# A change to a kernel

A Trainium2 kernel in Tile for eight cores. Each change is traced through the code before it is run; then its result is given, and at the end why.

## The inputs

From the reference program:

~~~python
D_MODEL = 2048
BATCH = 1
SEQ = 256
DEPTH = 2
W_CONV = D_MODEL // 2
HEAD_DIM = 64
N_Q_HEADS = (D_MODEL // 2) // HEAD_DIM
N_KV_HEADS = N_Q_HEADS // 4
GQA_GROUP = N_Q_HEADS // N_KV_HEADS
W_ATT = N_Q_HEADS * HEAD_DIM
W_KV = N_KV_HEADS * HEAD_DIM
W_MIX = W_CONV + W_ATT
IN_SPLITS = [W_CONV, W_CONV, W_CONV, W_ATT, W_KV, W_KV, W_ATT]
W_IN = sum(IN_SPLITS)
CONV_WIDTH = 31
CONV_PAD = CONV_WIDTH // 2
WINDOW = 128
BLK = 128
NUM_BUCKETS = 32
MAX_DISTANCE = 128
PLE_DIM = 256
EPS = 1e-6
NEG = -1e30
kernel_name = "hybrid_conv_swa_parallel_encoder"
_drawn_inputs = setup_float32
def setup_float32(seed: int = 0) -> dict:
    key = jax.random.key(0)
    ks = jax.random.split(key, 16)
    f32 = jnp.float32
    nrm = lambda k, shp, s: (jax.random.normal(k, shp, f32) * s)
    return {
        "x": nrm(ks[0], (BATCH, SEQ, D_MODEL), 1.0),
        "p": nrm(ks[1], (DEPTH, BATCH, SEQ, PLE_DIM), 1.0),
        "norm_g": 1.0 + nrm(ks[2], (DEPTH, D_MODEL), 0.02),
        "w_in": nrm(ks[3], (DEPTH, D_MODEL, W_IN), D_MODEL ** -0.5),
        "conv_w": nrm(ks[4], (DEPTH, CONV_WIDTH, W_CONV), CONV_WIDTH ** -0.5),
        "conv_b": nrm(ks[5], (DEPTH, W_CONV), 0.02),
        "cln_g": 1.0 + nrm(ks[6], (DEPTH, W_CONV), 0.02),
        "cln_b": nrm(ks[7], (DEPTH, W_CONV), 0.02),
        "sink": nrm(ks[8], (DEPTH, N_Q_HEADS), 0.5),
        "rel_bias": nrm(ks[9], (NUM_BUCKETS, N_Q_HEADS), 0.5),
        "w_out": nrm(ks[10], (DEPTH, W_MIX, D_MODEL), W_MIX ** -0.5),
        "w_pe": nrm(ks[11], (DEPTH, PLE_DIM, D_MODEL), PLE_DIM ** -0.5),
        "pe_g": 1.0 + nrm(ks[12], (DEPTH, D_MODEL), 0.02),
        "w_pg": nrm(ks[13], (DEPTH, D_MODEL, D_MODEL), D_MODEL ** -0.5),
        "final_g": 1.0 + nrm(ks[14], (D_MODEL,), 0.02),
    }
def setup_float32(seed=0):
    import zlib
    import numpy as np
    out = dict(_drawn_inputs(seed))
    spreads = {}
    factors = {'norm_g': 6.237,
     'conv_b': 4.911,
     'cln_g': 8.0,
     'cln_b': 8.0,
     'sink': 8.0,
     'pe_g': 23.48,
     'final_g': 7.728}
    for name, (base, spread) in spreads.items():
        noise = np.random.default_rng([zlib.crc32(name.encode()), seed]).standard_normal(out[name].shape)
        drawn = base * np.exp(spread * noise) if base else spread * noise
        out[name] = __import__('jax').numpy.asarray(drawn.astype(out[name].dtype))
    for name, factor in factors.items():
        out[name] = (out[name] * factor).astype(out[name].dtype)
    return out
def setup_inputs():
    return {k: jnp.asarray(v).astype(jnp.bfloat16) for k, v in setup_float32(0).items()}
~~~

## The kernel

This version passes the check below. Parts that the changes do not touch are left out, as marked.

~~~python
import numpy as np
import concourse.bass as bass
from concourse import mybir
from concourse.replica_groups import get_hbm_peer
BF = mybir.dt.bfloat16
F32 = mybir.dt.float32
FH = mybir.dt.float16
ALU = mybir.AluOpType
ACT = mybir.ActivationFunctionType
AX = mybir.AxisListType
ENG = mybir.EngineType
EPS = 1e-6
TAPS = (25, 24)
NEG = -1e30
SEG_OFF = {"val": 0, "glu": 1024, "z": 2048, "q": 3072, "k": 4096, "v": 4352, "bz": 4608}
SLOT = {"glu": 0, "val": 256, "q": 512, "bz": 768, "z": 1024, "k": 1280, "v": 1344}
def input_shard_spec():
    return {}
def _bucket_table():
    rel = np.arange(512) - 255
    half, max_exact = 16, 8
    ret = (rel > 0).astype(np.int32) * half
    n = np.abs(rel)
    large = max_exact + (np.log(np.maximum(n, 1) / max_exact) / np.log(128 / max_exact)
                         * (half - max_exact)).astype(np.int32)
# ... lines 26 to 32 left out
def kernel(tc, ins, outs):
    with tc.manual_schedule(engines={ENG.PE, ENG.DVE, ENG.Activation, ENG.SP, ENG.Pool}):
        _kernel(tc, ins, outs)
def _kernel(tc, ins, outs):
    nc = tc.nc
    sp = nc.sync
    V, A, P, T = nc.vector, nc.scalar, nc.gpsimd, nc.tensor
    out = outs[0]
    x, p = ins["x"], ins["p"]
    with tc.sbuf_pool(name="sb", bufs=1) as sb, tc.psum_pool(name="ps", bufs=8) as pp, \
            tc.tile_pool(name="dr", bufs=1, space=bass.MemoryType.DRAM) as dr:
        def ps(shape=(128, 512), dtype=F32):
            return pp.tile(list(shape), dtype, name="ps", tag="ps")
        def new(nm, shape, dt=F32, tag=None):
            return sb.tile(list(shape), dt, name=nm, tag=tag or nm)
        pt = new("pt", [128, 4, 256], BF)
        rng = new("rng", [16, 128], BF)
        A.dma_start(out=rng[:], in_=ins["norm_g"][0].rearrange("(k c) -> k c", c=128))
# ... lines 51 to 58 left out
        A.dma_start(out=xh[:, 1, :], in_=x[0, 128:256, bass.ds(aeven * 1024, 1024)])
        L2 = range(2)
        xr1 = [[new(f"xr1_{l}{i}", [128, 256], FH) for i in L2] for l in L2]
        xr2 = [new(f"xr2_{l}", [128, 2, 256], F32) for l in L2]
        xr3 = [new(f"xr3_{l}", [128, 256], FH) for l in L2]
        xr4 = [new(f"xr4_{l}", [128, 256], FH) for l in L2]
        mixA = [[new(f"mixA{l}{t}", [128, 8, 128], FH) for t in L2] for l in L2]
# ... lines 66 to 78 left out
        A.activation(out=warm[:], in_=wz[:, 0:1], func=ACT.Tanh)
# ... lines 80 to 84 left out
        V.tensor_copy(out=idb[:], in_=idf[:])
# ... lines 86 to 90 left out
        def load(out_, in_, depth=None):
            d = sp.dma_start(out=out_, in_=in_)
            if depth and len(chain) >= depth:
                tc.add_manual_dep(d.ins, chain[-depth].ins.name,
                                  mybir.DependencyInfo(mybir.DependencyClass.Sync, mybir.DependencyReason.DATA),
                                  reason="bound the loads queued ahead of an exchange")
            chain.append(d)
        win = [new(f"win{l}", [128, 8, 1408], BF, tag=f"win{l}") for l in L2]
        def load_win(l, seg, parts=1, depth=None, only=None):
            w = 64 if seg in "kv" else 256
            src = ins["w_in"][l].rearrange("(k p) c -> p k c", p=128)
            cs = bass.ds(pair * w + SEG_OFF[seg], w)
            n = 8 // parts
            for i in range(parts) if only is None else [only]:
                if l == 0:
                    s_ = src[:, bass.ds(par * 8 + i * n, n), cs]
                else:
                    s_ = ins["w_in"][l].rearrange("(r j p) c -> p r j c", p=128, j=2)[:, i * n:(i + 1) * n, bass.ds(par, 1), cs]
                    s_ = s_.rearrange("p r j c -> p (r j) c")
                load(win[l][:, i * n:(i + 1) * n, SLOT[seg]:SLOT[seg] + w], s_, depth)
# ... lines 111 to 139 left out
        V.tensor_copy(out=idh[:], in_=idf[:])
        idb2 = new("idb2", [128, 128], BF)
        V.tensor_scalar(out=idb2[:], in0=idf[:], scalar1=0.5, scalar2=None, op0=ALU.mult)
# ... lines 143 to 152 left out
        V.tensor_copy(out=selK[:, 64:128], in_=idb[:, 0:64])
        V.tensor_copy(out=selV[:], in_=idb[:, 64:128])
        with tc.collective(replica_groups=[list(range(8))], shared_outs=shared, sems=39) as cc:
            sems = list(cc.sems)
            def gather(dst, src, repeat="R p f -> S p R f", rearrange=None):
                s = sems.pop(0)
                inc = cc.remote_dma_broadcast_einops(dst[:], src, remote_sem=s, repeat=repeat if not rearrange else None,
                                                     rearrange=rearrange)
                cc.wait_inc(s, inc, acquire=[dst[:]])
            def swap(dst, src):
                s = sems.pop(0)
                for arm in tc.SwitchCoreId([ENG.Pool], n=128):
                    peer = get_hbm_peer(arm.pa)
                    cc.remote_dma(dst[:], src[:], remote_sem=s, pid=peer.peer_pid, routing_id=peer.peer_routing_id,
                                  dma_engine_mask=peer.peer_dma_mask)
                cc.wait_inc(s, 16, acquire=[dst[:]])
            def rsqrt_cols(nm, ssum, n, scale):
                tmp = new(nm + "_t", [128, n])
                V.tensor_scalar(out=tmp[:], in0=ssum, scalar1=scale, scalar2=EPS, op0=ALU.mult, op1=ALU.add)
                dst = new(nm, [128, n])
                P.tensor_tensor(out=dst[:], in0=tmp[:], in1=mhalf[:, 0:n], op=ALU.pow)
                return dst
            def rowcast(bc, src, ident):
                for i in range(src.shape[1]):
                    T.matmul(bc[:, 128 * i:128 * i + 128], lhsT=src[:, i:i + 1].broadcast_to([128, 128]), rhs=ident[:],
                             start=True, stop=True)
            def rowcast2(bc, nm, src):
                hi, lo = new(nm + "_hi", [128, 2], BF), new(nm + "_lo", [128, 2], BF)
                V.tensor_copy(out=hi[:], in_=src)
                V.tensor_tensor(out=lo[:], in0=src, in1=hi[:], op=ALU.subtract)
                for i in L2:
                    for term in (hi, lo):
                        T.matmul(bc[:, 128 * i:128 * i + 128], lhsT=term[:, i:i + 1].broadcast_to([128, 128]), rhs=idb2[:],
                                 start=term is hi, stop=term is lo)
            def fill(dst, n):
                for _ in range(n):
                    T.matmul(dst[:], lhsT=wz[:, 0:128], rhs=wz[:, 0:dst.shape[1]], start=True, stop=True)
# ... lines 190 to 195 left out
            def x_stat(t):
                junk = new(f"junk{t}", [128, 1024], BF, tag="junk")
                return A.activation(out=junk[:], in_=xh[:, t, :], func=ACT.Square, accum_out=xss[:, t:t + 1])
# ... lines 199 to 211 left out
            def load_ccw():
                tp = ps((128, 64), BF)
                T.transpose(tp[:, 0:62], rcw[:], idb[0:62, 0:62])
                V.tensor_copy(out=ccw[:], in_=tp[:, 0:62])
                V.tensor_copy(out=ccwf[:], in_=tp[:, 0:62])
            def build_diag(l):
                d = new(f"diag{l}", [128, 31, 128], BF, tag="diag")
                diag.append(d)
                if l == 1:
                    act_taps(1, 0, 15)
                    return
                for a, b in ((0, 8), (8, 16), (16, 24)):
                    diag_taps(0, a, b)
            def act_taps(l, a, b):
                for k in range(a, b):
                    A.activation(out=diag[l][:, k, :], in_=idb[:], func=ACT.Copy, scale=ccwf[:, 31 * l + k:31 * l + k + 1])
            def diag_taps(l, a, b):
                V.tensor_tensor(out=diag[l][:, a:b, :], in0=idb[:].unsqueeze(1).broadcast_to([128, b - a, 128]),
                                in1=ccw[:, 31 * l + a:31 * l + b].unsqueeze(2).broadcast_to([128, b - a, 128]), op=ALU.mult)
# ... lines 231 to 233 left out
            def load_cols():
                tp = ps((128, 128), BF)
                T.transpose(tp[:], rows[:], idb[:])
                V.tensor_copy(out=cols[:], in_=tp[:, 0:16])
# ... lines 238 to 242 left out
            def side_bias():
                for hh in L2:
                    tp = ps()
                    T.matmul(tp[:], lhsT=rb[:, hh:hh + 1].broadcast_to([33, 128]), rhs=bt[:], start=True, stop=True)
                    ts = new(f"ts{hh}", [128, 512], BF)
                    A.copy(out=ts[:], in_=tp[:])
                    td = dr.tile([128, 512], BF, name=f"td{hh}")
                    tds.append((td, ts))
            def side_store(g):
                gated(lambda: [load(td[:], ts[:]) for td, ts in tds], g)
            def side_read():
                for hh in L2:
                    tt = new(f"toep{hh}", [128, 384], BF)
                    d = tds[hh][0][:]
                    sp.dma_start(out=tt[:], in_=bass.AP(tensor=d.tensor, offset=d.offset + 127, ap=[[511, 128], [1, 384]]))
                    toep.append(tt)
            def load_e():
                load(pt[:], p.rearrange("l b (t p) c -> p (l b t) c", p=128))
                load(wpe[:], ins["w_pe"].rearrange("l (k p) c -> p (l k) c", p=128)[:, :, bass.ds(pid * 256, 256)])
            def load_wo(l_, ks):
                load_sq(wout[l_], ins["w_out"][l_], ks)
            def load_wg(l_, ks):
                load_sq(wpg[l_], ins["w_pg"][l_], ks)
            def load_xo():
                load(xo[:], x[0].rearrange("(t p) c -> p t c", p=128)[:, :, bass.ds(pid * 256, 256)])
            def load_tail():
                sp.dma_start(out=pegr[:], in_=ins["pe_g"][1:2, cs256].broadcast_to([128, 256]))
                sp.dma_start(out=fgr[:], in_=ins["final_g"][cs256].unsqueeze(0).broadcast_to([128, 256]))
            wout = [new("wo0", [128, 16, 256], BF)]
            wpg = [new("wg0", [128, 16, 256], BF)]
            def load_sq(dst, src, order, depth=3):
                for k in order:
                    load(dst[:, k:k + 4, :],
                         src.rearrange("(k p) c -> p k c", p=128)[:, k:k + 4, bass.ds(pid * 256, 256)], depth)
            def gated(fn, inst):
                n = len(chain)
                fn()
                tc.add_manual_dep(chain[n].ins, inst.ins.name,
                                  mybir.DependencyInfo(mybir.DependencyClass.Sync, mybir.DependencyReason.DATA),
                                  reason="keep the DMA queues free for exchanges")
# ... lines 283 to 287 left out
            def load_h():
                tp = ps((128, 512), BF)
                for j in L2:
                    for t in L2:
                        T.transpose(tp[:, 256 * j + 128 * t:256 * j + 128 * t + 128], xo[:, t, 128 * j:128 * j + 128], idb[:])
                A.copy(out=h[:].rearrange("p j c -> p (j c)"), in_=tp[:])
            def e_tr(tp, a, b):
                for i in range(a, b):
                    for t in L2:
                        T.transpose(tp[:, 256 * i + 128 * t:256 * i + 128 * t + 128],
                                    pt[:, 2 * (i // 2) + t, 128 * (i % 2):128 * (i % 2) + 128], idb[:])
# ... lines 299 to 310 left out
            def e_out(ep):
                v3 = [e_[:].rearrange("p (j c) -> p j c", j=2) for e_ in ep]
                A.activation(out=esq[:, 0:2, :], in_=v3[0], func=ACT.Square)
                for t in L2:
                    A.activation(out=esq[:, 2 + t, :], in_=ep[1][:, 256 * t:256 * t + 256], func=ACT.Square,
                                 accum_out=est[:, 2 + t:3 + t])
            def e_copy(ep):
                for i, e_ in enumerate(ep):
                    V.tensor_copy(out=eT[:, 2 * i:2 * i + 2, :], in_=e_[:].rearrange("p (j c) -> p j c", j=2))
            def e_stat(estp):
                for t in L2:
                    for j in L2:
                        T.matmul(estp[:, t:t + 1], lhsT=esq[:, j, 128 * t:128 * t + 128],
                                 rhs=onesb[:], start=j == 0, stop=j == 1)
            def e_send(estp):
                g = V.tensor_copy(out=est[:, 0:2], in_=estp)
                gated(lambda: load_win(1, "glu", 2, 3, 0), g)
                gather(est_all, est[:])
            def e_rstd(c):
                ess, est_ = new(f"ess{c}", [128, 2]), new(f"est_{c}", [128, 2])
                o = slice(2 * c, 2 * c + 2)
                V.tensor_reduce(out=ess[:], in_=est_all[:, :, o].rearrange("p r f -> p f r"), axis=AX.X, op=ALU.add)
                V.tensor_scalar(out=est_[:], in0=ess[:], scalar1=1.0 / 2048, scalar2=EPS, op0=ALU.mult, op1=ALU.add)
                P.tensor_tensor(out=re[:, o], in0=est_[:], in1=mhalf[:, 0:2], op=ALU.pow)
            pegh = new("pegh", [128, 256])
            def e_scale0(ebc):
                for j in L2:
                    V.scalar_tensor_tensor(out=eh[:, j, :], in0=eT[:, j, :], scalar=cols[:, 6 + j:7 + j],
                                           in1=ebc[:], op0=ALU.mult, op1=ALU.mult)
            def e_scale1():
                V.tensor_scalar(out=pegh[:], in0=pegr[:], scalar1=0.5, scalar2=None, op0=ALU.mult)
                for t in L2:
                    V.scalar_tensor_tensor(out=eh[:, 2 + t, :], in0=eT[:, 2 + t, :], scalar=re[:, 2 + t:3 + t],
                                           in1=pegh[:], op0=ALU.mult, op1=ALU.mult)
            rx = None
            for l in L2:
                def rhs(k, t):
                    if l == 0:
                        return hT[:, k, :]
                    return he[t][:, k, :]
                TS = [None] if l == 0 else [0, 1]
                def part(acc, base, o, t):
                    dst = acc[:, base:base + 256] if t is None else acc[:, base + 128 * t:base + 128 * t + 128]
                    for k in range(8):
                        T.matmul(dst, lhsT=win[l][:, k, o:o + 128], rhs=rhs(k, t), start=k == 0, stop=k == 7)
                def pair_part(acc, s):
                    for t in TS:
                        for c in L2:
                            part(acc, 256 * c, SLOT[s] + 128 * c, t)
                def own(acc):
                    return acc[:, bass.ds(vpar * 256, 256)]
                def theirs(acc):
                    return acc[:, bass.ds(apar, 256)]
                def tile_(nm, dt=F32, w=256, tag=None):
                    return new(nm + str(l), [128, w], dt, tag=tag or nm)
                def msum(nm, acc, recv):
                    s_ = tile_(nm + "m")
                    V.tensor_tensor(out=s_[:], in0=acc, in1=recv, op=ALU.add)
                    return s_
                def mscale(nm, s_, dt=F32, scale=None):
                    o = tile_(nm, dt)
                    if scale is None:
                        V.tensor_tensor(out=o[:], in0=s_[:], in1=rh[:], op=ALU.mult)
                    else:
                        V.scalar_tensor_tensor(out=o[:], in0=s_[:], scalar=scale, in1=rh[:], op0=ALU.mult, op1=ALU.mult)
                    return o
# ... lines 377 to 380 left out
                def half_rstd():
                    rbc = ps((128, 256))
                    rowcast2(rbc, f"rx{l}", rx[:, 0:2])
                    A.copy(out=rh[:], in_=rbc[:])
                if l == 0:
# ... lines 386 to 397 left out
                    xs2 = new("xs2", [128, 2])
                    V.tensor_tensor(out=xs2[:], in0=xss[:], in1=xsr[:], op=ALU.add)
                    rx = rsqrt_cols("rx", xs2[:], 2, 1.0 / 2048)
                    g = A.copy(out=st1[1][:], in_=theirs(vl))
                    swap(xr1[l][1], st1[1])
                    side_store(g)
                    load_win(0, "z", 2)
                    side_read()
                    kv, qq_ = ps((128, 256)), ps()
                    part(kv, 0, SLOT["k"], None)
                    half_rstd()
                    A.copy(out=st2[:, 0, :], in_=kv[:])
                    for k in range(8):
                        for c in L2:
                            T.matmul(qq_[:, 256 * c:256 * c + 256], lhsT=win[0][:, k, SLOT["q"] + 128 * c:SLOT["q"] + 128 * c + 128],
                                     rhs=hT[:, k, :], start=k + c == 0, stop=k + c == 8)
                else:
                    for acc, s in ((gl, "glu"), (vl, "val")):
                        for c in L2:
                            part(acc, 256 * c, SLOT[s] + 128 * c, 0)
                        if acc is gl:
                            stat1(1)
                    kv, qq_ = ps((128, 256)), ps()
                    part(kv, 0, SLOT["k"], 0)
                    diag_taps(1, 23, 31)
                    hss = new("hss", [128, 2])
                    V.tensor_reduce(out=hss[:], in_=hst[:].rearrange("p r f -> p f r"), axis=AX.X, op=ALU.add)
                    rx = rsqrt_cols("rx1", hss[:], 2, 1.0 / 2048)
                    for c in L2:
                        part(gl, 256 * c, SLOT["glu"] + 128 * c, 1)
                    A.copy(out=st1[0][:], in_=theirs(gl))
                    swap(xr1[l][0], st1[0])
                    for c in L2:
                        part(vl, 256 * c, SLOT["val"] + 128 * c, 1)
                    g = A.copy(out=st1[1][:], in_=theirs(vl))
                    swap(xr1[l][1], st1[1])
                    w1 = new("w1", [128, 32, 256], BF, tag="win0")
                    wout.append(w1[:, 0:16, :])
                    wpg.append(w1[:, 16:32, :])
                    gated(lambda: load_wo(1, (0, 4)), g)
                    part(kv, 0, SLOT["k"], 1)
                    A.copy(out=st2[:, 0, :], in_=kv[:])
                    half_rstd()
                    for t in L2:
                        for c in L2:
                            part(qq_, 256 * c, SLOT["q"] + 128 * c, t)
                ghm = msum("gh", own(gl), xr1[l][0][:])
                if l == 0:
                    diag_taps(0, 24, 27)
                gh = mscale("gh", ghm)
                vhm = msum("vh", own(vl), xr1[l][1][:])
                gt = tile_("gt")
                A.activation(out=gt[:], in_=gh[:], func=ACT.Tanh)
                gate_w1 = A.copy(out=st2[:, 1, :], in_=theirs(qq_))
                swap(xr2[l], st2)
                vh = mscale("vh", vhm)
                V.scalar_tensor_tensor(out=apad[:, 15:271], in0=gt[:], scalar=1.0, in1=vh[:], op0=ALU.add, op1=ALU.mult)
                if l == 1:
                    gated(lambda: (load_win(1, "bz", 2, 3), load_wo(1, (8, 12)), load_wg(1, (0,))), gate_w1)
                else:
                    gated(lambda: (load_e(), load_win(0, "bz", 2, 3), load_wo(0, (0,)), load_xo()), gate_w1)
                    load_cols()
                    V.tensor_scalar(out=halfg[:], in0=cols[:, 2:6], scalar1=0.5, scalar2=None, op0=ALU.mult)
                    V.tensor_copy(out=sinkf[:], in_=sink[:])
                cb = cols[:, l:l + 1]
                cps = [ps((128, 128)), ps((128, 128))]
                zl = ps()
                if l == 1:
                    for c in L2:
                        part(zl, 256 * c, SLOT["z"] + 128 * c, 0)
                def conv(t, a, b):
                    for k in range(a, b):
                        T.matmul(cps[t][:], lhsT=diag[l][:, k, :],
                                 rhs=apad[:, k + 128 * t:k + 128 * t + 128], start=k == 0, stop=k == 30 and t == 0)
                acc, acc16 = tile_("acc", F32, 128), tile_("acc16", FH, 128)
                def taps(a, b):
                    for k in range(a, b):
                        src, w = apad[:, k + 128:k + 256], ccwf[:, 31 * l + k:31 * l + k + 1]
                        if k == TAPS[l]:
                            V.tensor_scalar(out=acc[:], in0=src, scalar1=w, scalar2=None, op0=ALU.mult)
                        else:
                            V.scalar_tensor_tensor(out=(acc16 if k == 30 else acc)[:], in0=src, scalar=w, in1=acc[:],
                                                   op0=ALU.mult, op1=ALU.add)
                y16, ysq = tile_("y16", FH), tile_("ysq", BF)
                lp = ps((128, 16))
                def y_stats(t):
                    o = slice(128 * t, 128 * t + 128)
                    A.activation(out=y16[:, o], in_=cps[t][:], func=ACT.Identity, bias=cb)
                    A.activation(out=ysq[:, o], in_=cps[t][:], func=ACT.Square, bias=cb)
                def y_mm(t):
                    o = slice(128 * t, 128 * t + 128)
                    T.matmul(lp[:, t:t + 1], lhsT=y16[:, o], rhs=onesk[:], start=True, stop=True)
                    T.matmul(lp[:, 2 + t:3 + t], lhsT=ysq[:, o], rhs=onesk[:], start=True, stop=True)
                conv(0, 0, 31)
                y_stats(0)
                conv(1, 0, 12)
                taps(TAPS[l], TAPS[l] + 4)
                kvbm = msum("kvb", kv[:], xr2[l][:, 0, :])
                qbm = msum("qb", own(qq_), xr2[l][:, 1, :])
                kvb = mscale("kvb", kvbm, FH, 2.0)
                qb_ = mscale("qb", qbm, FH, 0.25)
                taps(TAPS[l] + 4, 31)
                kp, vp = ps((128, 256)), ps((128, 128))
                T.matmul(kp[:], lhsT=selK[:], rhs=kvb[:], start=True, stop=True)
                for kb in L2:
                    T.matmul(vp[:, 64 * kb:64 * kb + 64], lhsT=kvb[:, 128 * kb:128 * kb + 128], rhs=selV[:],
                             start=True, stop=True)
                kz, vz = tile_("kz", FH), tile_("vz", FH, 128)
                A.copy(out=kz[:], in_=kp[:])
                A.copy(out=vz[:], in_=vp[:])
                if l == 1:
# ... lines 509 to 514 left out
                def scores(hh):
                    for qq in L2:
                        o = sc[hh][:, 256 * qq:256 * qq + 256]
                        T.matmul(o, lhsT=qb_[64 * hh:64 * hh + 64, 128 * qq:128 * qq + 128],
                                 rhs=(kz if hh else kvb)[64 * hh:64 * hh + 64, :], start=True, stop=True)
                e = new(f"e{l}", [128, 4, 256], FH, tag="e")
                den, nm, es = tile_("den", F32, 4), tile_("nm", F32, 4), tile_("es", F32, 4)
                mx, ns = tile_("mx", F32, 4), tile_("ns", F32, 4)
                sb_ = new(f"sb{l}", [128, 4, 256], F32, tag="scb")
                def rowmax(hh):
                    for qq in L2:
                        i = 2 * hh + qq
                        V.tensor_tensor_reduce(out=sb_[:, i, :], in0=sc[hh][:, 256 * qq:256 * qq + 256],
                                               in1=toep[hh][:, 128 * (1 - qq):128 * (1 - qq) + 256], scale=1.0,
                                               scalar=sinkf[:, 2 * l + hh:2 * l + hh + 1], op0=ALU.add, op1=ALU.max,
                                               accum_out=mx[:, i:i + 1])
                    V.tensor_scalar(out=nm[:, 2 * hh:2 * hh + 2], in0=mx[:, 2 * hh:2 * hh + 2], scalar1=-1.0, scalar2=None,
                                    op0=ALU.mult)
                    V.tensor_scalar(out=ns[:, 2 * hh:2 * hh + 2], in0=mx[:, 2 * hh:2 * hh + 2], scalar1=-1.0,
                                    scalar2=sinkf[:, 2 * l + hh:2 * l + hh + 1], op0=ALU.mult, op1=ALU.add)
                def exps(hh):
                    for qq in L2:
                        i = 2 * hh + qq
                        A.activation(out=e[:, i, :], in_=sb_[:, i, :], func=ACT.Exp,
                                     bias=nm[:, i:i + 1], accum_out=den[:, i:i + 1])
                    if hh:
                        A.activation(out=es[:], in_=ns[:], func=ACT.Exp)
                def send_half(nm_, acc, dst):
                    st = tile_(nm_, FH)
                    g = A.copy(out=st[:], in_=theirs(acc))
                    swap(dst, st)
                    return g
                def silu_b(nm_, hh_, th_):
                    o = tile_(nm_ + "s")
                    V.scalar_tensor_tensor(out=o[:], in0=th_[:], scalar=1.0, in1=hh_[:], op0=ALU.add, op1=ALU.mult)
                    return o
                scores(0)
                if l == 0:
                    ptp = ps((128, 1024), BF)
                    e_tr(ptp, 0, 2)
                y_mm(1)
                lst = tile_("lst", F32, 4)
                gate_lst = V.tensor_copy(out=lst[:], in_=lp[:, 0:4])
                gather(lst_all[l], lst[:])
                rowmax(0)
                if l == 0:
                    gated(lambda: load_wo(0, (4, 8, 12)), gate_lst)
                    e_tr(ptp, 2, 4)
                    A.copy(out=pT[:].rearrange("p i c -> p (i c)"), in_=ptp[:])
                    scores(1)
                    pair_part(zl, "z")
                    exps(0)
                else:
                    for c in L2:
                        part(zl, 256 * c, SLOT["z"] + 128 * c, 1)
                    gated(lambda: load_wg(1, (4, 8)), send_half("st3", zl, xr3[l]))
                    scores(1)
                    exps(0)
                ls, rm = tile_("ls", F32, 4), tile_("rm", FH, 4)
                m2, var, var2 = tile_("m2", F32, 2), tile_("var", F32, 2), tile_("var2", F32, 2)
                V.tensor_reduce(out=ls[:], in_=lst_all[l][:].rearrange("p r f -> p f r"), axis=AX.X, op=ALU.add)
                V.tensor_tensor(out=m2[:], in0=ls[:, 0:2], in1=ls[:, 0:2], op=ALU.mult)
                V.tensor_tensor(out=var[:], in0=ls[:, 2:4], in1=m2[:], op=ALU.subtract)
                V.tensor_scalar(out=var2[:], in0=var[:], scalar1=0.0, scalar2=EPS, op0=ALU.max, op1=ALU.add)
                P.tensor_tensor(out=rm[:, 0:2], in0=var2[:], in1=mhalf[:, 0:2], op=ALU.pow)
                if l == 0:
                    gated(lambda: load_wg(0, (0, 4)), send_half("st3", zl, xr3[l]))
                rowmax(1)
                exps(1)
                V.tensor_tensor(out=rm[:, 2:4], in0=ls[:, 0:2], in1=rm[:, 0:2], op=ALU.mult)
                bl, lbc = ps(), ps()
                bzp = [(c, t) for t in TS for c in L2]
                nb = len(bzp) // 2
                for c, t in bzp[:nb]:
                    part(bl, 256 * c, SLOT["bz"] + 128 * c, t)
                rowcast(lbc, rm, idh)
                for c, t in bzp[nb:]:
                    part(bl, 256 * c, SLOT["bz"] + 128 * c, t)
                t1, t2, th, uh = tile_("t1", tag="ghm"), tile_("t2", tag="vhm"), tile_("lnt", tag="gt"), tile_("uh", tag="gh")
                uz, ya, yb = tile_("uz", tag="vh"), tile_("ya", FH), tile_("yb", FH)
                def ln_a(t, step):
                    o, o2 = slice(128 * t, 128 * t + 128), slice(256 + 128 * t, 384 + 128 * t)
                    if step == 0:
                        V.tensor_tensor(out=t1[:, o], in0=y16[:, o], in1=lbc[:, o], op=ALU.mult)
                    else:
                        V.tensor_tensor(out=t2[:, o], in0=t1[:, o], in1=lbc[:, o2], op=ALU.subtract)
                def ln_act(t):
                    o = slice(128 * t, 128 * t + 128)
                    A.activation(out=th[:, o], in_=t2[:, o], func=ACT.Tanh, scale=halfg[:, l:l + 1], bias=halfg[:, 2 + l:3 + l])
                    if t == 0:
                        A.activation(out=uh[:, o], in_=t2[:, o], func=ACT.Identity, scale=halfg[:, l:l + 1],
                                     bias=halfg[:, 2 + l:3 + l])
                def ln_b(t, step):
                    o = slice(128 * t, 128 * t + 128)
                    if step == 0:
                        V.tensor_tensor(out=uz[:, o], in0=uh[:, o], in1=zs[:, o], op=ALU.mult)
                    else:
                        V.scalar_tensor_tensor(out=ya[:, o], in0=th[:, o], scalar=1.0, in1=uz[:, o], op0=ALU.add, op1=ALU.mult)
                        gather(mixA[l][t], ya[:, o])
                prT = new(f"prT{l}", [128, 2, 512], FH, tag="prT")
                tpe = ps((128, 1024), FH)
                for kb in L2:
                    for i in range(4):
                        T.transpose(tpe[:, 512 * kb + 128 * i:512 * kb + 128 * i + 128], e[:, i, 128 * kb:128 * kb + 128], idh[:])
                zhm = msum("zh", own(zl), xr3[l][:])
                ln_a(0, 0)
                zh = mscale("zh", zhm)
                zt = tile_("zt")
                A.activation(out=zt[:], in_=zh[:], func=ACT.Tanh)
                ln_a(1, 0)
                ln_a(0, 1)
                dt_, rc4 = tile_("dt", F32, 4), tile_("rc4", FH, 4)
                V.tensor_tensor(out=dt_[:], in0=den[:], in1=es[:], op=ALU.add)
                ln_a(1, 1)
                with nc.allow_low_precision(reason="operand of an fp16 product"):
                    V.reciprocal(out=rc4[:], in_=dt_[:])
                g4 = send_half("st4", bl, xr4[l])
                gated(lambda: load_wg(1, (12,)) if l else load_wg(0, (8, 12)), g4)
                ln_act(0)
                zs = silu_b("z", zh, zt)
                V.tensor_copy(out=prT[:, 0, :], in_=tpe[:, 0:512])
                A.copy(out=prT[:, 1, :], in_=tpe[:, 512:1024])
                V.tensor_scalar(out=uh[:, 128:256], in0=t2[:, 128:256], scalar1=halfg[:, l:l + 1],
                                scalar2=halfg[:, 2 + l:3 + l], op0=ALU.mult, op1=ALU.add)
                bhm = msum("bh", own(bl), xr4[l][:])
                ln_b(0, 0)
                bh = mscale("bh", bhm)
                ln_act(1)
                bth = tile_("bt")
                A.activation(out=bth[:], in_=bh[:], func=ACT.Tanh)
                ln_b(0, 1)
                pv, recb = ps((128, 256)), ps((128, 256))
                for hh in L2:
                    for qq in L2:
                        i = 2 * hh + qq
                        T.matmul(recb[64 * hh:64 * hh + 64, 128 * qq:128 * qq + 128],
                                 lhsT=rc4[:, i:i + 1].broadcast_to([128, 64]), rhs=idh[:], start=True, stop=True)
                if l == 0:
                    ep = e_mm()
                else:
                    fill(pv, 4)
                for hh in L2:
                    for kb in L2:
                        T.matmul(pv[64 * hh:64 * hh + 64, :], lhsT=vz[:, 64 * kb:64 * kb + 64],
                                 rhs=prT[:, kb, 256 * hh:256 * hh + 256], start=kb == 0, stop=kb == 1)
                bhr = tile_("bhr", tag="bhm")
                V.tensor_tensor(out=bhr[:], in0=bh[:], in1=recb[:], op=ALU.mult)
                ln_b(1, 0)
                bs = silu_b("b", bhr, bth)
                ln_b(1, 1)
                for t in L2:
                    o = slice(128 * t, 128 * t + 128)
                    gy = V.tensor_tensor(out=yb[:, o], in0=pv[:, o], in1=bs[:, o], op=ALU.mult)
                    gather(mixB[l][t], yb[:, o])
                if l == 0:
                    e_out(ep)
                    load_h()
                    build_diag(1)
                wo = [[ps((128, 128)) for j in L2] for t in L2]
                hm16 = [[new(f"hm16{l}{t}{j}", [128, 128], FH, tag=f"hm16{t}{j}") for j in L2] for t in L2]
                hme = [new(f"hme{l}{t}", [128, 2, 128], F32, tag=f"hme{t}") for t in L2]
                if l == 1:
                    fill(wo[0][0], 18)
                for t in L2:
# ... lines 679 to 683 left out
                    for j in L2:
                        for k in range(8):
                            T.matmul(wo[t][j][:], lhsT=wout[l][:, k, 128 * j:128 * j + 128],
                                     rhs=mixA[l][t][:, k, :], start=k == 0, stop=False)
                for t in L2:
                    o = slice(128 * t, 128 * t + 128)
                    for j in L2:
                        for k in range(8):
                            T.matmul(wo[t][j][:], lhsT=wout[l][:, 8 + k, 128 * j:128 * j + 128],
                                     rhs=mixB[l][t][:, k, :], start=False, stop=k == 7)
                        last = V.tensor_tensor(out=hm16[t][j][:], in0=wo[t][j][:], in1=h[:, j, o], op=ALU.add)
                        gather(hma[l][t][j], hm16[t][j][:])
                        if l == 0 and (t, j) == (0, 0):
                            e_rstd(0)
                if l == 0:
                    gated(lambda: (load_win(1, "glu", 2, 3, 1), load_win(1, "val", 2, 3), load_tail()), last)
                    for t in L2:
                        for j in L2:
                            V.tensor_tensor(out=hme[t][:, j, :], in0=wo[t][j][:],
                                            in1=h[:, j, 128 * t:128 * t + 128], op=ALU.add)
                    e_rstd(1)
                sqs = [new(f"sq{l}{t}", [128, 2, 128], BF, tag=f"sq{t}") for t in L2]
                stp = ps((128, 2))
                def stat_mm(t):
                    for j in L2:
                        T.matmul(stp[:, t:t + 1], lhsT=sqs[t][:, j, :], rhs=onesb[:], start=j == 0, stop=j == 1)
                def stat1(t):
                    stat_mm(t)
                    if t == 1:
                        hs = new("hs", [128, 2])
                        V.tensor_copy(out=hs[:], in_=stp[:])
                        gather(hst, hs[:])
                def gate(t, done):
                    o = slice(128 * t, 128 * t + 128)
                    wgs = [ps((128, 128)), ps((128, 128))]
                    th = new(f"gth{l}{t}", [128, 2, 128], F32, tag=f"gth0{t}")
                    ge = new(f"ge{l}{t}", [128, 2, 128], F32, tag=f"ge0{t}")
                    for j in L2:
                        for r in range(8):
                            T.matmul(wgs[j][:], lhsT=wpg[l][:, 2 * r, 128 * j:128 * j + 128], rhs=hma[l][t][0][:, r, :],
                                     start=r == 0, stop=False)
                    if t == 0:
                        ebc = ps((128, 256))
                        rowcast2(ebc, "re", re[:, 0:2])
                        e_scale0(ebc)
                    for j in L2:
                        for r in range(8):
                            T.matmul(wgs[j][:], lhsT=wpg[l][:, 2 * r + 1, 128 * j:128 * j + 128], rhs=hma[l][t][1][:, r, :],
                                     start=False, stop=r == 7)
                        A.activation(out=th[:, j, :], in_=wgs[j][:], func=ACT.Tanh, scale=0.5)
                    def mul_e(j):
                        V.scalar_tensor_tensor(out=ge[:, j, :], in0=th[:, j, :], scalar=1.0, in1=eh[:, j, o], op0=ALU.add,
                                               op1=ALU.mult)
                    def add_h(j):
                        V.tensor_tensor(out=h[:, j, o], in0=ge[:, j, :], in1=hme[t][:, j, :], op=ALU.add)
                    mul_e(0)
                    add_h(0)
                    mul_e(1)
                    done(t, 0)
                    add_h(1)
                    done(t, 1)
                    A.activation(out=sqs[t][:], in_=h[:, :, o], func=ACT.Square)
                if l == 0:
                    pays = [new(f"pay{t}", [128, 4, 2, 128], FH) for t in L2]
                    def payload(t, j):
                        src = h[:, j:j + 1, 128 * t:128 * t + 128].broadcast_to([128, 4, 128])
                        if j == 0:
                            A.activation(out=pays[t][:, :, j, :], in_=src, func=ACT.Copy, scale=cols[:, 10:11])
                        else:
                            g = V.tensor_scalar(out=pays[t][:, :, j, :], in0=src, scalar1=cols[:, 11:12], scalar2=None,
                                                op0=ALU.mult)
                        if j == 1:
                            gather(he[t], pays[t][:].rearrange("p a j c -> p (a j) c"), rearrange="R p S f -> S p R f")
                            if t == 0:
                                gated(lambda: (load_win(1, "k", 1, 3), load_win(1, "v", 1, 3)), g)
                            else:
                                gated(lambda: (load_win(1, "q", 2, 3), load_win(1, "z", 2, 3)), g)
                    gate(0, payload)
                    gate(1, payload)
                    stat1(0)
                    diag_taps(1, 15, 23)
                    continue
                ots = [new(f"ot{t}", [128, 2048], BF, tag="xg" if t else "xh") for t in L2]
                ht = [new(f"ht{t}", [128, 256]) for t in L2]
                ge = [new(f"get{t}", [128, 256], F32, tag=f"ge0{t}") for t in L2]
                gth = [new(f"gtht{t}", [128, 256], F32, tag=f"gth0{t}") for t in L2]
                fbs = [new(f"fb{t}", [128, 256], FH) for t in L2]
                fs = [new(f"fs{t}", [128, 2]) for t in L2]
                rfs = []
                def residual():
                    for t in L2:
                        tp = ps((128, 256), FH)
                        for j in L2:
                            T.transpose(tp[:, 128 * j:128 * j + 128], hm16[t][j][:], idh[:])
                        V.tensor_tensor(out=hme[t][:].rearrange("p j c -> p (j c)"), in0=tp[:], in1=eh[:, 2 + t, :], op=ALU.add)
                def finish_r(t):
                    fss, tmp, rf = new(f"fss{t}", [128, 1]), new(f"rft{t}", [128, 1]), new(f"rf{t}", [128, 1])
                    V.tensor_reduce(out=fss[:], in_=fst[t][:].rearrange("p r f -> p (r f)"), axis=AX.X, op=ALU.add)
                    yield
                    V.tensor_scalar(out=tmp[:], in0=fss[:], scalar1=1.0 / 2048, scalar2=EPS, op0=ALU.mult, op1=ALU.add)
                    P.tensor_tensor(out=rf[:], in0=tmp[:], in1=mhalf[:, 0:1], op=ALU.pow)
                    rfs.append(rf)
                    yield
                def finish_o(t, a, c):
                    o = slice(1024 * a, 1024 * a + 1024)
                    dst = ots[t][:, o].rearrange("p (r j f) -> p r j f", r=4, j=2)[:, :, c, :]
                    src = fin[t][c][:, 4 * a:4 * a + 4, :]
                    if a and (t == 0 or c == 0):
                        A.activation(out=dst, in_=src, func=ACT.Copy, scale=rfs[t][:, 0:1])
                    else:
                        V.tensor_scalar(out=dst, in0=src, scalar1=rfs[t][:, 0:1], scalar2=None, op0=ALU.mult)
                    if c:
                        (A if a else sp).dma_start(out=out[0, 128 * t:128 * t + 128, o], in_=ots[t][:, o])
                def finish(t):
                    for a, c in ((0, 0), (1, 0), (0, 1), (1, 1)):
                        finish_o(t, a, c)
                def gate_mm(t, jin, wgs, c):
                    for r in range(8):
                        T.matmul(wgs[c][:], lhsT=hma[l][t][jin][:, r, :], rhs=wpg[l][:, 2 * r + jin, 128 * c:128 * c + 128],
                                 start=r + jin == 0, stop=r + jin == 8)
# ... lines 804 to 812 left out
                    def mul_e(o):
                        V.tensor_tensor(out=ge[t][:, o], in0=gth[t][:, o], in1=eh[:, 2 + t, o], op=ALU.mult)
                    def add_h(c, o):
                        V.tensor_tensor(out=ht[t][:, o], in0=ge[t][:, o], in1=hme[t][:, c, :], op=ALU.add)
                    def scale_g(o):
                        V.tensor_tensor(out=fbs[t][:, o], in0=ht[t][:, o], in1=fgr[:, o], op=ALU.mult)
# ... lines 819 to 840 left out
~~~

## The check

Each version is built for the chip and then run in the instruction-level simulator with its race detector on. The run must end, and the outputs must be finite and agree with the reference within bounds. A version can fail by a data race, a semaphore race, a deadlock, NaN or inf, wrong values, a read of memory that it has not written, or a refusal by the build. The simulator fills memory that was never written with NaN and refuses most reads of bytes that still belong to an earlier tile. Tile gives a tile its slot at its first write; tiles of one tag take their slots in the order in which the code first writes them, while other ready work may be reordered; a deadlock over slots is found when the kernel is built.

## Change 1, to the kernel above

~~~diff
--- before.py
+++ after.py
@@ -10,7 +10,7 @@
 AX = mybir.AxisListType
 ENG = mybir.EngineType
 EPS = 1e-6
-TAPS = (25, 24)
+TAPS = (24, 22)
 NEG = -1e30
 SEG_OFF = {"val": 0, "glu": 1024, "z": 2048, "q": 3072, "k": 4096, "v": 4352, "bz": 4608}
 SLOT = {"glu": 0, "val": 256, "q": 512, "bz": 768, "z": 1024, "k": 1280, "v": 1344}
@@ -324,7 +324,7 @@
                                  rhs=onesb[:], start=j == 0, stop=j == 1)
             def e_send(estp):
                 g = V.tensor_copy(out=est[:, 0:2], in_=estp)
-                gated(lambda: load_win(1, "glu", 2, 3, 0), g)
+                gated(lambda: load_wg(0, (12,)), g)
                 gather(est_all, est[:])
             def e_rstd(c):
                 ess, est_ = new(f"ess{c}", [128, 2]), new(f"est_{c}", [128, 2])
@@ -434,7 +434,7 @@
                     w1 = new("w1", [128, 32, 256], BF, tag="win0")
                     wout.append(w1[:, 0:16, :])
                     wpg.append(w1[:, 16:32, :])
-                    gated(lambda: load_wo(1, (0, 4)), g)
+                    gated(lambda: (load_win(1, "z", 2, 3, 1), load_wo(1, (0,))), g)
                     part(kv, 0, SLOT["k"], 1)
                     A.copy(out=st2[:, 0, :], in_=kv[:])
                     half_rstd()
@@ -453,18 +453,15 @@
                 vh = mscale("vh", vhm)
                 V.scalar_tensor_tensor(out=apad[:, 15:271], in0=gt[:], scalar=1.0, in1=vh[:], op0=ALU.add, op1=ALU.mult)
                 if l == 1:
-                    gated(lambda: (load_win(1, "bz", 2, 3), load_wo(1, (8, 12)), load_wg(1, (0,))), gate_w1)
+                    gated(lambda: (load_win(1, "bz", 2, 3), load_wo(1, (4, 8, 12))), gate_w1)
                 else:
-                    gated(lambda: (load_e(), load_win(0, "bz", 2, 3), load_wo(0, (0,)), load_xo()), gate_w1)
+                    gated(lambda: (load_e(), load_win(0, "bz", 2, 3)), gate_w1)
                     load_cols()
                     V.tensor_scalar(out=halfg[:], in0=cols[:, 2:6], scalar1=0.5, scalar2=None, op0=ALU.mult)
                     V.tensor_copy(out=sinkf[:], in_=sink[:])
                 cb = cols[:, l:l + 1]
                 cps = [ps((128, 128)), ps((128, 128))]
                 zl = ps()
-                if l == 1:
-                    for c in L2:
-                        part(zl, 256 * c, SLOT["z"] + 128 * c, 0)
                 def conv(t, a, b):
                     for k in range(a, b):
                         T.matmul(cps[t][:], lhsT=diag[l][:, k, :],
@@ -558,15 +555,15 @@
                 gather(lst_all[l], lst[:])
                 rowmax(0)
                 if l == 0:
-                    gated(lambda: load_wo(0, (4, 8, 12)), gate_lst)
+                    gated(lambda: load_wo(0, (0, 4, 8)), gate_lst)
                     e_tr(ptp, 2, 4)
                     A.copy(out=pT[:].rearrange("p i c -> p (i c)"), in_=ptp[:])
                     scores(1)
                     pair_part(zl, "z")
                     exps(0)
                 else:
-                    for c in L2:
-                        part(zl, 256 * c, SLOT["z"] + 128 * c, 1)
+                    gated(lambda: load_wg(1, (0,)), gate_lst)
+                    pair_part(zl, "z")
                     gated(lambda: load_wg(1, (4, 8)), send_half("st3", zl, xr3[l]))
                     scores(1)
                     exps(0)
@@ -578,71 +575,49 @@
                 V.tensor_scalar(out=var2[:], in0=var[:], scalar1=0.0, scalar2=EPS, op0=ALU.max, op1=ALU.add)
                 P.tensor_tensor(out=rm[:, 0:2], in0=var2[:], in1=mhalf[:, 0:2], op=ALU.pow)
                 if l == 0:
-                    gated(lambda: load_wg(0, (0, 4)), send_half("st3", zl, xr3[l]))
+                    gated(lambda: (load_wo(0, (12,)), load_xo(), load_wg(0, (0,))), send_half("st3", zl, xr3[l]))
                 rowmax(1)
                 exps(1)
                 V.tensor_tensor(out=rm[:, 2:4], in0=ls[:, 0:2], in1=rm[:, 0:2], op=ALU.mult)
                 bl, lbc = ps(), ps()
                 bzp = [(c, t) for t in TS for c in L2]
-                nb = len(bzp) // 2
-                for c, t in bzp[:nb]:
-                    part(bl, 256 * c, SLOT["bz"] + 128 * c, t)
                 rowcast(lbc, rm, idh)
-                for c, t in bzp[nb:]:
+                for c, t in bzp:
                     part(bl, 256 * c, SLOT["bz"] + 128 * c, t)
                 t1, t2, th, uh = tile_("t1", tag="ghm"), tile_("t2", tag="vhm"), tile_("lnt", tag="gt"), tile_("uh", tag="gh")
                 uz, ya, yb = tile_("uz", tag="vh"), tile_("ya", FH), tile_("yb", FH)
-                def ln_a(t, step):
-                    o, o2 = slice(128 * t, 128 * t + 128), slice(256 + 128 * t, 384 + 128 * t)
-                    if step == 0:
-                        V.tensor_tensor(out=t1[:, o], in0=y16[:, o], in1=lbc[:, o], op=ALU.mult)
-                    else:
-                        V.tensor_tensor(out=t2[:, o], in0=t1[:, o], in1=lbc[:, o2], op=ALU.subtract)
-                def ln_act(t):
-                    o = slice(128 * t, 128 * t + 128)
-                    A.activation(out=th[:, o], in_=t2[:, o], func=ACT.Tanh, scale=halfg[:, l:l + 1], bias=halfg[:, 2 + l:3 + l])
-                    if t == 0:
-                        A.activation(out=uh[:, o], in_=t2[:, o], func=ACT.Identity, scale=halfg[:, l:l + 1],
-                                     bias=halfg[:, 2 + l:3 + l])
-                def ln_b(t, step):
-                    o = slice(128 * t, 128 * t + 128)
-                    if step == 0:
-                        V.tensor_tensor(out=uz[:, o], in0=uh[:, o], in1=zs[:, o], op=ALU.mult)
-                    else:
-                        V.scalar_tensor_tensor(out=ya[:, o], in0=th[:, o], scalar=1.0, in1=uz[:, o], op0=ALU.add, op1=ALU.mult)
-                        gather(mixA[l][t], ya[:, o])
+                hg, hb = halfg[:, l:l + 1], halfg[:, 2 + l:3 + l]
+                V.tensor_tensor(out=t1[:], in0=y16[:], in1=lbc[:, 0:256], op=ALU.mult)
+                V.tensor_tensor(out=t2[:], in0=t1[:], in1=lbc[:, 256:512], op=ALU.subtract)
+                A.activation(out=th[:], in_=t2[:], func=ACT.Tanh, scale=hg, bias=hb)
+                V.tensor_scalar(out=uh[:], in0=t2[:], scalar1=hg, scalar2=hb, op0=ALU.mult, op1=ALU.add)
                 prT = new(f"prT{l}", [128, 2, 512], FH, tag="prT")
                 tpe = ps((128, 1024), FH)
                 for kb in L2:
                     for i in range(4):
                         T.transpose(tpe[:, 512 * kb + 128 * i:512 * kb + 128 * i + 128], e[:, i, 128 * kb:128 * kb + 128], idh[:])
                 zhm = msum("zh", own(zl), xr3[l][:])
-                ln_a(0, 0)
+                dt_, rc4 = tile_("dt", F32, 4), tile_("rc4", FH, 4)
                 zh = mscale("zh", zhm)
                 zt = tile_("zt")
                 A.activation(out=zt[:], in_=zh[:], func=ACT.Tanh)
-                ln_a(1, 0)
-                ln_a(0, 1)
-                dt_, rc4 = tile_("dt", F32, 4), tile_("rc4", FH, 4)
                 V.tensor_tensor(out=dt_[:], in0=den[:], in1=es[:], op=ALU.add)
-                ln_a(1, 1)
+                g4 = send_half("st4", bl, xr4[l])
+                gated(lambda: load_wg(1, (12,)) if l else load_wg(0, (4, 8)), g4)
                 with nc.allow_low_precision(reason="operand of an fp16 product"):
                     V.reciprocal(out=rc4[:], in_=dt_[:])
-                g4 = send_half("st4", bl, xr4[l])
-                gated(lambda: load_wg(1, (12,)) if l else load_wg(0, (8, 12)), g4)
-                ln_act(0)
                 zs = silu_b("z", zh, zt)
-                V.tensor_copy(out=prT[:, 0, :], in_=tpe[:, 0:512])
-                A.copy(out=prT[:, 1, :], in_=tpe[:, 512:1024])
-                V.tensor_scalar(out=uh[:, 128:256], in0=t2[:, 128:256], scalar1=halfg[:, l:l + 1],
-                                scalar2=halfg[:, 2 + l:3 + l], op0=ALU.mult, op1=ALU.add)
+                V.tensor_tensor(out=uz[:], in0=uh[:], in1=zs[:], op=ALU.mult)
+                for t in L2:
+                    o = slice(128 * t, 128 * t + 128)
+                    V.scalar_tensor_tensor(out=ya[:, o], in0=th[:, o], scalar=1.0, in1=uz[:, o], op0=ALU.add, op1=ALU.mult)
+                    gather(mixA[l][t], ya[:, o])
+                for kb in L2:
+                    A.copy(out=prT[:, kb, :], in_=tpe[:, 512 * kb:512 * kb + 512])
                 bhm = msum("bh", own(bl), xr4[l][:])
-                ln_b(0, 0)
                 bh = mscale("bh", bhm)
-                ln_act(1)
                 bth = tile_("bt")
                 A.activation(out=bth[:], in_=bh[:], func=ACT.Tanh)
-                ln_b(0, 1)
                 pv, recb = ps((128, 256)), ps((128, 256))
                 for hh in L2:
                     for qq in L2:
@@ -659,9 +634,7 @@
                                  rhs=prT[:, kb, 256 * hh:256 * hh + 256], start=kb == 0, stop=kb == 1)
                 bhr = tile_("bhr", tag="bhm")
                 V.tensor_tensor(out=bhr[:], in0=bh[:], in1=recb[:], op=ALU.mult)
-                ln_b(1, 0)
                 bs = silu_b("b", bhr, bth)
-                ln_b(1, 1)
                 for t in L2:
                     o = slice(128 * t, 128 * t + 128)
                     gy = V.tensor_tensor(out=yb[:, o], in0=pv[:, o], in1=bs[:, o], op=ALU.mult)
@@ -696,7 +669,7 @@
                         if l == 0 and (t, j) == (0, 0):
                             e_rstd(0)
                 if l == 0:
-                    gated(lambda: (load_win(1, "glu", 2, 3, 1), load_win(1, "val", 2, 3), load_tail()), last)
+                    gated(lambda: (load_win(1, "glu", 2, 3), load_win(1, "val", 2, 3), load_tail()), last)
                     for t in L2:
                         for j in L2:
                             V.tensor_tensor(out=hme[t][:, j, :], in0=wo[t][j][:],
@@ -757,7 +730,7 @@
                             if t == 0:
                                 gated(lambda: (load_win(1, "k", 1, 3), load_win(1, "v", 1, 3)), g)
                             else:
-                                gated(lambda: (load_win(1, "q", 2, 3), load_win(1, "z", 2, 3)), g)
+                                gated(lambda: (load_win(1, "q", 2, 3), load_win(1, "z", 2, 3, 0)), g)
                     gate(0, payload)
                     gate(1, payload)
                     stat1(0)
~~~

### Trace

1. Hunks in diff order.
- `TAPS = (24, 22)`: the split point between conv taps done by TensorE and taps done by VectorE for query tile 1.
- `e_send`: the gated load becomes `load_wg(0, (12,))`, into `wpg[0]`.
- Layer 1, after the second swap: the gated loads become `z` part 1 into `win1`, then `load_wo(1, (0,))` into `w1` (tag `win0`).
- `gate_w1` loads: `wo(1)` takes 4, 8, 12, and layer 0 loses `wo(0,(0,))` and `load_xo`.
- The early layer 1 `zl` matmuls are removed.
- `gate_lst` loads: `wo(0)` 0, 4, 8; layer 1 gets `load_wg(1,(0,))` and `pair_part(zl, "z")`.
- The layer 0 `st3` gate takes `wo(0)` 12, `xo` and `wg(0)` 0.
- The layer norm helpers `ln_a`, `ln_act`, `ln_b` become whole-width instructions on `t1,t2,th,uh,uz`; `st4` is sent earlier relative to them; `prT` is copied by ScalarE alone; `rowcast(lbc)` precedes all `bl` matmuls.
- `last`: `glu` is loaded in both parts. The second `he` gate: `z` part 0 only.

2. TAPS. Does every tap get counted once? Layer 0: `taps(24, 28)` takes k=24 as `tensor_scalar`, which starts `acc`, then 25..27; `taps(28, 31)` takes 28, 29 and 30, and k=30 writes `acc16`. Layer 1: `taps(22, 26)` starts at 22, then `taps(26, 31)` ends at 30. The source for k=30 is `apad[:, 158:286]`, which is also the widest slice that `conv(0, 0, 31)` took through VectorE before. `conv(1, 0, 12)` is printed; the continuation from 12 to the split, the addition of `acc16` and `y_stats(1)` are not printed. The initial test is `k == TAPS[l]`, so the printed half follows the constant. No printed line shows a literal 25 or 24 tied to it: `diag_taps(0, 24, 27)` builds the diagonals for tile 0, which needs all 31. The unseen half is set aside.

3. Layer 0 weights. Does each chunk of `wo0` and `wg0` have a writer before its reader? `wo0`: (0,4,8) at `gate_lst`, (12,) at `st3`; 16 chunks in all. `wg0`: (0,) at `st3`, (4,8) at `st4`, (12,) in `e_send`. The call of `e_send` is not printed, but `e_rstd(0)` reads `est_all` in the output loop at `(t, j) == (0, 0)`, and only `gather(est_all, est[:])` fills it, so `e_send` precedes. `gate(0, payload)` comes after that loop, so chunk 12 is written before `wpg[l][:, 2 * r, ...]` reads it. Complete.

4. `xo`. Its printed reader is `load_h()`, called after `e_out(ep)`; the load is now issued at `st3`, earlier in the code. The transposes take their dependency from the tile's write. Nothing printed reads `xo` in between.

5. Layer 1 weights. `win1`: `glu` 0 and 1, `val` 0 and 1 at `last`; `k`, `v` at the first `he`; `q` and `z` part 0 at the second; `z` part 1 after the second swap; `bz` at `gate_w1`. For `only=1`, `n = 4`, i=1, so the rows are 4:8 of `win1` at columns 1024:1280, and the source takes `[:, 4:8, par]`; `only=0` gives 0:4. `pair_part(zl, "z")` reads k=0..7 after both. `wo(1)`: 0, then 4, 8, 12. `wg(1)`: 0, then 4, 8, then 12. None is missing, none is loaded twice.

6. Can the SP queue deadlock? `gated` puts its wait on `chain[n]`, the first load that `fn` issues, and loads after it sit behind it on SP. Layer 1: z part 1 waits for `g`, the copy of `vl`, which needs `val` weights issued earlier. `wo(1,(0,))` needs the slot of `win0`, whose last readers are the layer 0 `bz` matmuls. `bz` waits for `gate_w1`, a copy of `qq_`, which needs `q`, not `bz`. `wg(1,(0,))` waits for `gate_lst`, a copy of `lp`, which needs conv and `y_mm(1)`; neither needs a load queued after it. `wg(1,(4,8))` waits for the copy of `zl`, and z was loaded before. Layer 0: `wo(0,(12,))` waits for the copy of `zl`; its z weights came at `load_win(0, "z", 2)`. `wg(0,(12,))` waits for the copy of `estp`, whose matmuls read `esq`, not `wpg`. The `depth` wait points at an older load of the same chain. Every edge points backward in the code.

7. PSUM slots. The pool has 8 slots of tag `ps`, taken at first write. Layer 1 `zl` is now first written after `cps`, `kp`, `vp` and `sc[0]`, so it is held for a shorter time. When `zl` is written in layer 1, `gl`, `vl`, `kv` and `qq_` have had their last readers (`msum`, the `st` copies, `kvbm`, `qbm`). Next come `sc[1]`, then `lbc`, `bl`, `tpe`: live together are `zl`, at most two `sc`, `lbc`, `bl`, `tpe`, six. Then `recb`, `ep` in layer 0 and `pv`: by `recb` the reader of `rc4` stands behind `zhm` and `t2`, which free `zl` and `lbc`, leaving `bl`, `tpe`, `recb`, two `ep`, `pv`. That fits in 8. The swap of first writes between `lbc` and `bl` follows code order.

8. Can the compute engines wait in a ring? VectorE: `rm[:,2:4]`, `t1`, `t2`, `uh`, `zhm`, `zh`, `dt_`, `rc4`, `zs`, `uz`, two `ya`, `bhm`, `bh`. ScalarE: `exps(1)`, `th`, `zt`, copy of `bl`, two `prT` copies, `bth`. TensorE: `lbc`, `bl`, transposes of `e`, `recb`, `pv`. `t1` needs `lbc`, which needs `rm`; `th` needs `t2`; `zt` needs `zh`; `zs` needs `zt`; `ya` needs `th` and `uz`; `recb` needs `rc4`. The copy of `bl` stands behind `zt` on ScalarE, and `bl` needs the `bz` weights and stands behind `lbc` on TensorE. `bhm` needs the peer's `st4`, sent before any `ya`. No ring.

9. Pool and semaphores. One `sems.pop(0)` per exchange; the diff removes and adds no exchange: `lst`, `st3`, `st4`, two `mixA`, two `mixB` remain. The two `mixA` gathers now follow `st4` consecutively, alike on all cores. Receivers are separate tiles per layer (`xr4[l]`, `mixA[l][t]`), so a faster peer cannot overwrite a tile still being read from the other layer.

10. PSUM access. `t1` reads `lbc[:, 0:256]` and `t2` reads `lbc[:, 256:512]`, one PSUM operand each, with the other operand in SBUF. Could VectorE read while TensorE writes the second half of the bank? The Trainium skill, under PSUM, states that two engines on one bank and quadrant collide even at different columns; Tile serializes any same-bank pair of two engines within a tensor, so `t1` follows all four `rowcast` matmuls. The `prT` copies are both on ScalarE, after the eight transposes, and read fp16 from PSUM into SBUF, which is a legal read.

11. Accumulation. `pair_part` for layer 1 runs four groups in one bank: (t,c) = (0,0), (0,1), (1,0), (1,1), columns 0:128, 256:384, 128:256, 384:512. Each group's `start` clears bits over the bank; the Trainium skill's page on PSUM says that clears bits and not data, and each group ends at k=7 before the next starts. The four `bl` groups are equally sequential. Partial sums survive.

12. Names and values. `uh` is now written whole by VectorE with two fp32 column scalars `hg` and `hb`; halves 0 and 1 both get `t2*hg+hb`, the same as before. `th` full width before `ya`; `uz` full width before `ya`. `t1` shares `ghm`, `uh` shares `gh`, `uz` shares `vh`: their previous tiles' last readers are `mscale`, the gate and the `apad` product, all issued much earlier. The removed helpers have no printed caller left.

13. Weighing. The riskiest new access is layer 1 reading `win1` columns of z from two separately gated loads; `load_win(1, "z", 2, 3, 1)` before `pair_part` closes it. What stays open is the unprinted conv continuation, whose split must follow `TAPS`. No printed line leads to a failure, so the forecast is that the version passes.

Verdict before the run: it passes the check (chance of passing: 88 in 100).

### Result

The version passed the check.

## Why change 1 passed

A near version read memory that it had not written, or went out of bounds:

~~~text
concourse.bass_interp.WorkerFailure: Worker process crashed during simulation: 2 (exit code 1), 3 (exit code 1), 4 (exit code 1), 5 (exit code 1), 6 (exit code 1), 7 (exit code 1), 8 (exit code 1)
Worker 2 raised RuntimeError: Attempt to read data for sbuf tensor w1_2090 (id: 183) accessed memory that's potentially conflicting with
- win0_176 (line 47, id: 52)
(The other workers' errors are in this exception's `raised`, and on stderr.)
~~~

From that version to this one:

~~~diff
--- before.py
+++ after.py
@@ -563,4 +563,5 @@
                     exps(0)
                 else:
+                    gated(lambda: load_wg(1, (0,)), gate_lst)
                     pair_part(zl, "z")
                     gated(lambda: load_wg(1, (4, 8)), send_half("st3", zl, xr3[l]))
~~~

The weights of layer 1's gate are views of one tile: `w1 = new("w1", [128, 32, 256], BF, tag="win0")`, with `wpg.append(w1[:, 16:32, :])`. `w1` takes over the bytes of `win0`, so each four-chunk piece must be loaded before `gate_mm` reads it as `wpg[l][:, 2 * r + jin, ...]`.

The change drops `load_wg(1, (0,))` from the `gate_w1` list, and that is where it could most easily have broken. The added `gated(lambda: load_wg(1, (0,)), gate_lst)` puts the piece back. With it the layer 1 calls cover `wpg` chunks 0, 4, 8 and 12, which is all 16, and `load_wo(1, (0,))` with `load_wo(1, (4, 8, 12))` covers the other half of `w1`.

The near version lacks exactly that line, so `w1[:, 16:20, :]` was never written. The message says a read of `w1_2090` met bytes potentially conflicting with `win0_176`: the bytes still belonged to the earlier tile of the tag. The message does not name the reading instruction; it is likely the first `gate_mm` matmul of layer 1, which starts at chunk 0. The rule, that most reads of bytes that still belong to an earlier tile are refused, comes from the checker.

On a chip. No chip run of this version is shown, and a pass in the simulator leaves that open.

The trace in hindsight. The forecast was right. Step 5 decided it: it lists `wg(1)` as "0, then 4, 8, then 12", complete with no chunk loaded twice, and step 6 shows that its gate, the copy of `lp`, waits for no later load. Step 13 names z as "The riskiest new access"; the near version shows that chunk 0 of `wpg[1]` was at least as exposed, though step 5 had closed it. Step 2 is false in "The source for k=30 is `apad[:, 158:286]`, which is also the widest slice that `conv(0, 0, 31)` took": the source is right, but `conv(0, 0, 31)` reads at most `apad[:, 30:158]`, and its `T.matmul` calls run on TensorE, not VectorE. Step 1 is false in "`st4` is sent earlier relative to them": before the change `send_half("st4", ...)` stood ahead of `ln_act(0)` and both writes of `uh`, and now it stands after `th` and `uh`; only against the reciprocal does it move ahead. Step 4's "earlier in the code" holds only against `load_h()`: the change moves `load_xo()` later, from the `gate_w1` list to the `st3` gate. None of these slips bears on the forecast. The open doubt, the unprinted rest of the tile 1 convolution, rested on left-out lines; the pass settles it for this check.

To carry over. When a change moves chunked weight loads between gates, and the weights reuse an earlier tile's slot, list per layer every chunk the matmuls read and find the one load that writes it before the read.
